# A change to a kernel

A Trainium2 kernel in raw Bass. Each change is traced through the code before it is run; then its result is given, and at the end why.

## The inputs

From the reference program:

~~~python
D_MODEL = 1024
BATCH = 1
SEQ = 512
DEPTH = 2
RMS_EPS = 1e-6
NEG_INF = -1e30
Q_BLOCK = 128
GLA_HEADS = 4
GLA_DK = 64
GLA_DV = 128
GLA_GATE_RANK = 16
GLA_TAU = 16.0
GLA_CHUNK = 64
DSA_HEADS = 4
DSA_HEAD_DIM = 64
IDX_HEADS = 8
IDX_DIM = 32
DSA_TOPK = 256
MLA_HEADS = 4
MLA_Q_RANK = 192
MLA_KV_RANK = 128
MLA_NOPE_DIM = 64
MLA_ROPE_DIM = 32
MLA_V_DIM = 64
MLA_QK_DIM = MLA_NOPE_DIM + MLA_ROPE_DIM
ROPE_THETA = 10000.0
D_FF = 4 * D_MODEL
GLA_WIDTH = GLA_HEADS * GLA_DV
DSA_WIDTH = DSA_HEADS * DSA_HEAD_DIM
MLA_WIDTH = MLA_HEADS * MLA_V_DIM
D_MIX = GLA_WIDTH + DSA_WIDTH + MLA_WIDTH
IN_SPLITS = (
    GLA_HEADS * GLA_DK,
    GLA_HEADS * GLA_DK,
    GLA_WIDTH,
    GLA_WIDTH,
    GLA_GATE_RANK,
    DSA_WIDTH,
    DSA_WIDTH,
    DSA_WIDTH,
    IDX_HEADS * IDX_DIM,
    IDX_DIM,
    IDX_HEADS,
    MLA_Q_RANK,
    MLA_KV_RANK,
    MLA_ROPE_DIM,
)
D_IN = sum(IN_SPLITS)
kernel_name = "hybrid_gla_dsa_mla_parallel_heads"
def setup_inputs(seed: int = 0) -> dict:
    key = jax.random.key(seed)
    ks = jax.random.split(key, 24)
    f32 = jnp.float32
    def dense(k, shape, fan_in, scale=1.0):
        return jax.random.normal(k, shape, f32) * (scale * fan_in ** -0.5)
    def gain(k, shape):
        return 1.0 + 0.02 * jax.random.normal(k, shape, f32)
    res_scale = (2 * DEPTH) ** -0.5
    return {
        "x": jax.random.normal(ks[0], (BATCH, SEQ, D_MODEL), f32),
        "attn_norm": gain(ks[1], (DEPTH, D_MODEL)),
        "w_in": dense(ks[2], (DEPTH, D_MODEL, D_IN), D_MODEL),
        "gla_gate_up": dense(ks[3], (DEPTH, GLA_GATE_RANK, GLA_HEADS * GLA_DK), GLA_GATE_RANK),
        "gla_gate_bias": 0.1 * jax.random.normal(ks[4], (DEPTH, GLA_HEADS * GLA_DK), f32),
        "gla_out_norm": gain(ks[5], (DEPTH, GLA_HEADS, GLA_DV)),
        "dsa_q_norm": gain(ks[6], (DEPTH, DSA_HEAD_DIM)),
        "dsa_k_norm": gain(ks[7], (DEPTH, DSA_HEAD_DIM)),
        "dsa_out_norm": gain(ks[8], (DEPTH, DSA_HEADS, DSA_HEAD_DIM)),
        "mla_q_latent_norm": gain(ks[9], (DEPTH, MLA_Q_RANK)),
        "mla_kv_latent_norm": gain(ks[10], (DEPTH, MLA_KV_RANK)),
        "mla_w_uq": dense(ks[11], (DEPTH, MLA_Q_RANK, MLA_HEADS * MLA_QK_DIM), MLA_Q_RANK),
        "mla_w_ukv": dense(ks[12], (DEPTH, MLA_KV_RANK, MLA_HEADS * (MLA_NOPE_DIM + MLA_V_DIM)), MLA_KV_RANK),
        "mla_q_norm": gain(ks[13], (DEPTH, MLA_QK_DIM)),
        "mla_k_norm": gain(ks[14], (DEPTH, MLA_QK_DIM)),
        "mla_out_norm": gain(ks[15], (DEPTH, MLA_HEADS, MLA_V_DIM)),
        "w_out": dense(ks[16], (DEPTH, D_MIX, D_MODEL), D_MIX, res_scale),
        "mlp_norm": gain(ks[17], (DEPTH, D_MODEL)),
        "w_up": dense(ks[18], (DEPTH, D_MODEL, D_FF), D_MODEL),
        "w_down": dense(ks[19], (DEPTH, D_FF, D_MODEL), D_FF, res_scale),
    }
def setup_inputs(seed=0):
    import zlib
    import numpy as np
    out = dict(_drawn_inputs(seed))
    spreads = {}
    factors = {'gla_gate_bias': 3.843,
     'gla_out_norm': 6.698,
     'dsa_q_norm': 6.673,
     'dsa_k_norm': 6.726,
     'dsa_out_norm': 6.32,
     'mla_q_latent_norm': 7.266,
     'mla_kv_latent_norm': 4.711,
     'mla_q_norm': 6.879,
     'mla_k_norm': 7.346,
     'mla_out_norm': 5.911,
     'mlp_norm': 3.119}
    for name, (base, spread) in spreads.items():
        noise = np.random.default_rng([zlib.crc32(name.encode()), seed]).standard_normal(out[name].shape)
        drawn = base * np.exp(spread * noise) if base else spread * noise
        out[name] = __import__('jax').numpy.asarray(drawn.astype(out[name].dtype))
    for name, factor in factors.items():
        out[name] = (out[name] * factor).astype(out[name].dtype)
    return out
~~~

## The kernel

This version passes the check below. Parts that the changes do not touch are left out, as marked.

~~~python
from contextlib import ExitStack
import numpy as np
import concourse.bass as bass
from concourse import mybir
F32 = mybir.dt.float32
F32R = mybir.dt.float32r
ALU = mybir.AluOpType
ACT = mybir.ActivationFunctionType
P = 128
T = 512
D = 1024
KB = D // P
TB = T // P
DEPTH = 2
D_FF = 4096
EPS = 1e-6
NEG = -1e30
TAKEN = -3e38
GLA_H, GLA_DK, GLA_DV, RANK, TAU, CHUNK = 4, 64, 128, 16, 16.0, 64
H, DH = 4, 64
IDX_H, IDX_D = 8, 32
MIXED = [0, 1, 6, 7, 2, 3, 4, 5]
MIX_OF = [("gla", 0), ("gla", 1), ("out", 0), ("out", 1), ("gla", 2), ("gla", 3), ("out", 2), ("out", 3), ("out", 4)]
TOPK = min(256, T // 4)
SEL_AT = {1: 0, 2: 2 * P, 3: 5 * P, 4: 9 * P}
Q_RANK, KV_RANK, NOPE, ROPE = 192, 128, 64, 32
QK = NOPE + ROPE
NCHUNK = T // CHUNK
_WIDTHS = [256, 256, 512, 512, RANK, 256, 256, 256, IDX_H * IDX_D, IDX_D, IDX_H, Q_RANK, KV_RANK, ROPE]
_C = np.concatenate([[0], np.cumsum(_WIDTHS)]).tolist()
GQ, GK, GV, GG, GLR, DQ, DK, DV, IQ, IK, IW, CQ, CKV, KR, D_IN = _C
UNITS = ["iq0", "iq1", "small", "dv", "dv", "dv", "cq", "ckv", "dq0", "dq1", "dk0", "dk1",
         "gq0", "gq1", "gk0", "gk1", "gg0", "gg1", "gg2", "gg3", "gv", "gv", "gv", "gv"]
N_IN = len(UNITS)
N_OUT = KB
GROUPS = D_FF // (8 * P)
N_MLP = GROUPS * 16
# ... lines 38 to 44 stand in the diff
    0, 8, 16, 18, 22, 23, 24, 26, 28, 29, 30, 31, 33)
W_GATE = 40
W_UQ = W_GATE + 256
W_UK = W_UQ + 2 * H * P
W_UV = W_UK + H * NOPE
N_PAR = W_UV + H * DH
C_ID = 0
C_BLK = C_ID + P
C_ROT = C_BLK + P
C_EPS = C_ROT + ROPE
C_GM = C_EPS + 1
C_CAUSAL = C_GM + P
C_SCAN = C_CAUSAL + T
C_COS = C_SCAN + T
N_CONST = C_COS + T
class Sem:
    def __init__(self, ctx, nc, name, per, start=0):
        self.sem = ctx.enter_context(nc.semaphore(name))
        self.per, self.start = per, start
    def at(self, layer, k):
        return self.sem, layer * self.per + (self.start + k + 1)
N_ATT = 2 * H * TB
LEAD, LAG, PLANES = 3, 2, 4
PAIR = 2 * TB
SCORE_SLOT = {2: 1}
OUT_SLOT = {1: 0, 6: 1}
STAT_SLOT = {j + 2 + half: 2 * pr + half for j, pr in OUT_SLOT.items() for half in range(2)}
CHOSEN_SLOT = {2: 1, 4: 2, 5: 3}
GATE_SLOT = {6: 0, 7: 1, 27: 2, 28: 3}
N_MLA = H * TB
TURNING = [f"lg{j}" for j in range(LEAD)]
for _j in range(N_MLA):
    TURNING += [f"lg{_j + LEAD}"] if _j + LEAD < N_MLA else []
    TURNING += [f"gs{2 * SCORE_SLOT[_j] + i}" for i in range(2)] if _j in SCORE_SLOT else []
    TURNING += [f"gst{STAT_SLOT[_j]}"] if _j in STAT_SLOT else []
PAIR_LEAD = 4
TAIL = []
for _j in range(N_MLA - PAIR_LEAD, N_ATT):
    if _j % 2 == 0 and _j + PAIR_LEAD < N_ATT:
        TAIL += [(f"lg{i}", (3, 7, 2, 6)[i % 4]) for i in (_j + PAIR_LEAD, _j + PAIR_LEAD + 1)]
    if _j % PAIR == LAG + 3:
        TAIL += [(f"aost{_j // PAIR - 1}", 6)]
TAIL += [("aost3", 7), ("aost4", 3)]
LATE, SOON = slice(0, P), slice(P, T)
def part_of(j):
    pr, r = divmod(j % N_MLA, 2 * TB)
    qb, hp = divmod(r, 2)
    return pr, (TB - 1 - qb if j >= N_ATT - PAIR else qb), hp
USES = (
    [("iq0", 0), ("iq1", 1), ("small", 2), ("xstat", 3), ("rcol", 3),
     ("dv0", 4), ("dv1", 5), ("dv2", 6), ("dv3", 7), ("cq", 1), ("glr", 6)]
    + [(f"rel{i}", 2 + i % 4) for i in range(3 * IDX_H)]
    + [("ckv", 0), ("gz0", 6), ("gz1", 7), ("dq0", 1), ("cqst", 6), ("ckvst", 7)]
    + [("dq1", 0), ("dqst0", 2), ("mq0", 4), ("dk0", 1), ("mqst0", 6)]
    + [("dqst1", 3), ("mq1", 5), ("dk1", 0), ("mqst1", 7), ("dkst0", 2), ("mq2", 4)]
    + [("gq0", 1), ("mqst2", 6), ("dkst1", 3), ("mq3", 5)]
    + [("gq1", 0), ("mqst3", 7), ("krot", 2), ("mk0", 4)]
    + [("gk0", 1), ("mkst0", 6), ("mk1", 5), ("gk1", 0), ("mkst1", 7), ("mv0", 4)]
    + [("gg0", 1), ("mv1", 5), ("gg1", 0), ("gg2", 1), ("ketr0", 2), ("ketr1", 3), ("gg3", 0)]
    + [("gv0", 4), ("gv1", 5), ("gv2", 6), ("gv3", 7)]
    + [("gs0", 0), ("gs1", 1)] + [(name, (2, 3, 6)[i % 3]) for i, name in enumerate(TURNING)]
    + [("inc00", 4), ("inc01", 5), ("inc10", 7), ("inc11", 1)]
    + [(f"go{h}", 7 * (h % 2)) for h in range(GLA_H)]
    + [(f"pt{j}", 4 + j % 2) for j in range(N_ATT)]
    + [(f"ao{b}", 1 - b % 2) for b in range(5)]
    + TAIL
    + [(f"out{d}", 4 + d % 2) for d in range(KB)] + [("mstat", 6)]
)
NO_FILL = ("ao0", "ao1", "ao2", "ao3", "ao4")
class Banks:
    def __init__(self, ctx, nc):
        self.place, self.per, self.fills = {}, [0] * 8, [0] * 8
# ... lines 117 to 144 left out
def build_trunk(nc, x_in, stream, params, consts, out):
    with ExitStack() as ctx:
# ... lines 147 to 238 left out
        raw_loaded = [ctx.enter_context(nc.semaphore(f"raw_loaded{i}")) for i in range(2)]
# ... lines 240 to 242 left out
        hi_ready = S("hi_ready", N_UNIT)
        lo_ready = S("lo_ready", N_UNIT, start=2)
# ... lines 245 to 287 left out
        def unit_done(l, u):
            if u >= N_IN:
                return B.filled(l, f"out{u - N_IN}")
# ... lines 291 to 306 left out
        def _(sp):
            sp.dma_start(raw[:, 0, 0:T], stream[0][:, 0:T]).then_inc(half_loaded, 16)
            sp.dma_start(raw[:, 0, T:2 * T], stream[0][:, T:2 * T]).then_inc(raw_loaded[0], 16)
            for d in (2, 4, 6, 7):
                sp.dma_start(x[:, d], x_in[:, d]).then_inc(x_loaded[d], 16)
            sp.dma_start(raw[:, 1], stream[1]).then_inc(raw_loaded[1], 16)
            with sp.Fori(1, DEPTH * N_UNIT // 2) as i:
                for s in range(2):
                    sp.wait_ge(lo_ready.sem, 2 * i + (s + 1))
                    sp.dma_start(raw[:, s], stream[2 * i + s]).then_inc(raw_loaded[s], 16)
# ... lines 317 to 324 left out
        def _(pool):
# ... lines 326 to 340 left out
            for l in range(DEPTH):
# ... lines 342 to 350 left out
                pool.wait_ge(*lo_ready.at(l, POOL_LOW[0] + AHEAD - 1))
                for u in POOL_LOW:
                    pool.wait_ge(*hi_ready.at(l, u + AHEAD))
                    pool.tensor_tensor(wl[:, u % 2], raw[:, u % 2], wh[:, u % 2], ALU.subtract)\
                        .then_inc(lo_ready.sem, 1)
# ... lines 356 to 379 left out
        def _(pe):
            def weights_ready(l, u):
                pe.wait_ge(*lo_ready.at(l, u))
            def n_block(k):
                return slice(k * P, (k + 1) * P)
            def feature_unit(l, u, name, act_h, act_l, order=range(KB), before=None):
# ... lines 386 to 391 left out
                for n, k in enumerate(order):
                    if before is not None:
                        before(k)
# ... lines 395 to 435 left out
            for l in range(DEPTH):
# ... lines 437 to 444 left out
                def unit(u, before=None):
                    feature_unit(l, u, UNITS[u], xgh, xgl, before=before)
# ... lines 447 to 464 left out
                    name = f"mk{pr}"
                    pe.wait_ge(*nrs_used.at(l, 1))
                    pe.wait_ge(*B.vacant(l, name))
                    c = W_UK + pr * 2 * NOPE
                    pe.matmul(B[name][:], par[:, c:c + 2 * NOPE], ckvn[:], start=True, stop=True)\
                        .then_inc(*B.on_fill(name))
                def mla_k_stat(pr):
                    name = f"mkst{pr}"
                    pe.wait_ge(*nsq_ready.at(l, norm_index(name)))
                    pe.wait_ge(*krsq_ready.at(l, 0))
                    pe.wait_ge(*B.vacant(l, name))
                    pe.matmul(B[name][:], blk, sq_of(name), start=True, stop=False)
                    pe.matmul(B[name][:], turn_rows[:], cqn[:, 1], start=False, stop=True)\
                        .then_inc(*B.on_fill(name))
                def mla_v(i):
                    name = f"mv{i}"
                    pe.wait_ge(*B.vacant(l, name))
                    vcols = par[:, W_UV:N_PAR]
                    for j in range(2):
                        tb = 2 * i + j
                        m = pe.matmul(B[name][:, j * 256:(j + 1) * 256], ckvn[:, tb * P:(tb + 1) * P], vcols,
                                      start=True, stop=True)
                    m.then_inc(*B.on_fill(name))
                pe.wait_ge(*dn_freed[0].at(l, -1))
                alone(pe)
                unit(0, before=x_part)
                pe.wait_ge(*dn_freed[1].at(l, -1))
                alone(pe)
                unit(1)
                unit(2)
                total("xstat", 0)
                def column_factor():
                    pe.wait_ge(*rb_ready.at(l, 0))
                    pe.wait_ge(*B.vacant(l, "rcol"))
                    for tb in range(TB):
                        m = pe.transpose(B["rcol"][:, tb * P:(tb + 1) * P], rb[:, tb * P:(tb + 1) * P], ident)
                    m.then_inc(*B.on_fill("rcol"))
                token_units(l, 3, DV_BLOCKS, DVW, "dv", between=column_factor)
                pe.wait_ge(*B.freed(l, "iq1"))
                pe.wait_ge(*ik_ready.at(l, 3))
                def relevance(g):
                    for i in range(4 * g, 4 * g + 4):
                        pe.wait_ge(*B.vacant(l, f"rel{i}"))
                    for i in range(4 * g, 4 * g + 4):
                        qb, h = REL[i]
                        n = (qb + 1) * P
                        r = slice(32 * (h % 4), 32 * (h % 4) + 32)
                        pe.matmul(B[f"rel{i}"][:, 0:n], iqT[r, h // 4, qb * P:(qb + 1) * P], ikr[r, 0:n],
                                  start=True, stop=True).then_inc(*B.on_fill(f"rel{i}"))
                def midway(g):
                    return lambda k: relevance(g) if k == KB // 2 else None
                unit(6, before=midway(0))
                pe.wait_ge(*B.freed(l, "dv1"))
                pe.wait_ge(*B.freed(l, "dv3"))
                pe.wait_ge(*B.vacant(l, "glr"))
                for tb in range(TB):
                    m = pe.transpose(B["glr"][0:RANK, tb * P:(tb + 1) * P],
                                     dvt[:, tb, DVW - RANK:DVW], ident)
                m.then_inc(*B.on_fill("glr"))
                relevance(1)
                unit(7, before=midway(2))
                pe.wait_ge(*B.freed(l, "glr"))
                for pr in range(2):
                    pe.wait_ge(*B.vacant(l, f"gz{pr}"))
                    pe.matmul(B[f"gz{pr}"][:], par[:, W_GATE + pr * P:W_GATE + (pr + 1) * P], glrs[:],
                              start=True, stop=True).then_inc(*B.on_fill(f"gz{pr}"))
                relevance(3)
                unit(8, before=midway(4))
                pe.wait_ge(*nsq_ready.at(l, 0))
                pe.wait_ge(*B.vacant(l, "cqst"))
                pe.wait_ge(*rows_ready.at(0, 4))
                pe.matmul(B["cqst"][:], ones[:], sqb[:, 0], start=True, stop=False)
# ... lines 537 to 543 stand in the diff
                mla_q_stat(0)
                stat(l, "dqst1", blk, sq_of("dqst1"))
                mla_q(1)
                unit(11)
                mla_q_stat(1)
                stat(l, "dkst0", blk, sq_of("dkst0"))
                mla_q(2)
                unit(12)
                mla_q_stat(2)
                stat(l, "dkst1", blk, sq_of("dkst1"))
                mla_q(3)
                unit(13)
                mla_q_stat(3)
                pe.wait_ge(*krg_ready.at(l, 0))
                pe.wait_ge(*B.vacant(l, "krot"))
                alone(pe)
                pe.matmul(B["krot"][QK:P], con[64:QK, C_ROT:C_ROT + ROPE], kT[64:QK, 2],
                          start=True, stop=True, tile_position=(64, QK)).then_inc(*B.on_fill("krot"))
                mla_k(0)
                unit(14)
                mla_k_stat(0)
                mla_k(1)
                unit(15)
                mla_k_stat(1)
                mla_v(0)
                unit(16)
                mla_v(1)
                unit(17)
                unit(18)
                for pr in range(2):
                    pe.wait_ge(*kend_ready.at(l, pr))
                    pe.wait_ge(*B.vacant(l, f"ketr{pr}"))
                    for tb in range(TB):
                        m = pe.transpose(B[f"ketr{pr}"][:, tb * P:(tb + 1) * P],
                                         tf[:, pr, tb * P:(tb + 1) * P], ident)
                    m.then_inc(*B.on_fill(f"ketr{pr}"))
                unit(19)
                token_units(l, 20, [(0, 2), (2, 4), (4, 6), (6, 8)], GLA_H * GLA_DV, "gv")
                pe.wait_ge(*B.freed(l, "gq1"))
                pe.wait_ge(*B.freed(l, "gk1"))
                def gla_scores(pr):
                    for hp in range(2):
                        pe.wait_ge(*B.vacant(l, f"gs{2 * pr + hp}"))
                    alone(pe)
                    for c in range(NCHUNK):
                        r = slice(CHUNK * (c % 2), CHUNK * (c % 2) + CHUNK)
                        keys = slice(c * CHUNK, (c + 1) * CHUNK)
                        for hp in range(2):
                            h, k = 2 * pr + hp, slice(GLA_DK * hp, GLA_DK * hp + GLA_DK)
                            m = pe.matmul(B[f"gs{h}"][r, c // 2 * CHUNK:(c // 2 + 1) * CHUNK],
                                          kinv[k, pr, keys], gqp[k, h, keys], start=True, stop=True)
                            if c == NCHUNK - 1:
                                m.then_inc(*B.on_fill(f"gs{h}"))
                def gla_out(pr):
                    pair = slice(2 * pr, 2 * pr + 2)
                    for hp in range(2):
                        pe.wait_ge(*B.freed(l, f"gs{2 * pr + hp}"))
                    pe.wait_ge(*B.freed(l, f"inc{pr}1"))
                    for half in range(2):
                        name = f"go{2 * pr + half}"
                        pe.wait_ge(*B.vacant(l, name))
                        out_c = by_chunk(B[name][:])
                        for t in range(TB // 2):
                            tb = TB // 2 * half + t
                            for hp in range(2):
                                h = 2 * pr + hp
                                pe.matmul(out_c[:, 2 * t:2 * t + 2, hp], gvt[:, tb, h * GLA_DV:(h + 1) * GLA_DV],
                                          sct[:, hp, tb].rearrange("p (c q) -> p c q", c=2),
                                          start=(hp == 0), stop=False)
                            for c in (2 * tb, 2 * tb + 1):
                                if c == 0:
                                    continue
# ... lines 616 to 645 left out
                    name = f"ao{j // PAIR if j < N_ATT - 2 else 4}"
                    if j % PAIR == 0 or j == N_ATT - 2:
                        pe.wait_ge(*B.vacant(l, name))
                    pe.wait_ge(*B.freed(l, f"pt{j}"))
                    pe.wait_ge(*B.freed(l, f"pt{j + 1}"))
                    v = vm if j < N_MLA else dvt
                    for kb in range(qb + 1):
                        for hp in range(2):
                            h = 2 * pr + hp
                            m = pe.matmul(B[name][hp * 64:(hp + 1) * 64, qb * P:(qb + 1) * P],
                                          v[:, kb, h * DH:(h + 1) * DH], probs_t(j + hp)[:, kb * P:(kb + 1) * P],
                                          start=(kb == 0), stop=(kb == qb))
                            if kb == qb:
                                m.then_inc(weighed.sem, 1)
                pe.wait_ge(*nrs_used.at(l, norm_index("mkst1")))
                pe.wait_ge(*B.freed(l, "mv1"))
                FIRST_OUT = {N_ATT - 1: (0, 3), N_ATT: (3, 5)}
                def first_out(d, n0, n1):
                    s, name = (N_IN + d) % 2, f"out{d}"
                    if n0 == 0:
                        weights_ready(l, N_IN + d)
                        pe.wait_ge(*B.vacant(l, name))
                    for n in range(n0, n1):
                        k = MIXED[n]
                        pe.wait_ge(*mix_ready.at(l, n if n < KB - 1 else KB))
                        wk_h, wk_l = wh[:, s, n_block(k)], wl[:, s, n_block(k)]
                        pe.matmul(B[name][:], wk_l, xgh[:, k], start=(n == 0), stop=False)
                        pe.matmul(B[name][:], wk_h, xgh[:, k], start=False, stop=False)
                        m = pe.matmul(B[name][:], wk_h, xgl[:, k], start=False, stop=(n == KB - 1))
                    if n1 == KB:
                        m.then_inc(*B.on_fill(name))
                gla_scores(0)
                for j in range(LEAD):
                    logits(j)
                def increments(pr):
                    for half in range(2):
                        name = f"inc{pr}{half}"
                        pe.wait_ge(*B.vacant(l, name))
                        for c in range(4 * half, min(4 * half + 4, NCHUNK - 1)):
                            for hp in range(2):
                                h = 2 * pr + hp
                                m = pe.matmul(B[name][hp * 64:(hp + 1) * 64, (c % 4) * P:(c % 4 + 1) * P],
                                              ke[:, c % 2, c // 2, h * GLA_DK:(h + 1) * GLA_DK],
                                              gvt[:, c // 2, h * GLA_DV:(h + 1) * GLA_DV], start=True, stop=True)
                        m.then_inc(*B.on_fill(name))
                for tb in range(TB):
                    pe.wait_ge(*B.freed(l, f"gv{tb}"))
                pe.wait_ge(*B.freed(l, "ketr1"))
                increments(0)
                for j in range(N_ATT + LAG):
                    if j + LEAD < N_MLA:
                        logits(j + LEAD)
                    if j in SCORE_SLOT:
                        gla_scores(SCORE_SLOT[j])
                    if j < N_ATT:
                        turn(j)
                    if j == 0:
                        increments(1)
                    if j in STAT_SLOT:
                        h = STAT_SLOT[j]
                        stat(l, f"gst{h}", ones[:], sq_of(f"gst{h}"))
                    if j % PAIR == LAG + 3 and j > PAIR:
                        b = j // PAIR - 1
                        stat(l, f"aost{b}", blk, sq_of(f"aost{b}"))
                    if j in OUT_SLOT:
                        gla_out(OUT_SLOT[j])
                    if j >= LAG and (j - LAG) % 2 == 1:
                        weigh_pair(j - LAG - 1)
                    if j % 2 == 0 and N_MLA <= j + PAIR_LEAD < N_ATT:
                        logits_pair(j + PAIR_LEAD)
                    if j in FIRST_OUT:
                        first_out(0, *FIRST_OUT[j])
# ... lines 718 to 726 stand in the diff
                    for w in waits:
                        pe.wait_ge(*w)
                    for k in range(KB):
                        if before is not None:
                            before(k)
                        pe.matmul(B.t[s][:], wl[:, s, n_block(k)], src_h[:, k], start=(k == 0), stop=False)
                        pe.matmul(B.t[s][:], wh[:, s, n_block(k)], src_h[:, k], start=False, stop=False)
                        m = pe.matmul(B.t[s][:], wh[:, s, n_block(k)], src_l[:, k], start=False, stop=(k == KB - 1))
                    m.then_inc(filled.sem, 1)
                def up_group(g, before=None):
                    with pe.Fori(0, 4) as p:
                        for s in range(2):
                            mlp_unit(s, [(lo_ready.sem, l * N_UNIT + g * 16 + p * 2 + (N_IN + N_OUT + s + 3)),
                                         (up_freed[s].sem, l * 16 + g * 4 + p + 1),
                                         (dn_freed[s].sem, l * 16 + g * 4 + 1)],
                                     xmh, xml, up_filled[s], before if s == 0 else None)
                def down_group(g):
                    def hidden_part(k):
                        if k == 0:
                            pe.wait_ge(hl_ready.sem, l * 32 + g * 8 + (KB - 2 + 2))
                        if k >= KB - 2:
                            pe.wait_ge(hl_ready.sem, l * 32 + g * 8 + (k + 3))
                    with pe.Fori(0, 4) as p:
                        for s in range(2):
                            mlp_unit(s, [(lo_ready.sem, l * N_UNIT + g * 16 + p * 2 + (N_IN + N_OUT + 8 + s + 3)),
                                         (up_freed[s].sem, l * 16 + g * 4 + 5),
                                         (dn_freed[s].sem, l * 16 + g * 4 + p + 1)],
                                     hh, hl, dn_filled[s], hidden_part if s == 0 else None)
                def gained_part(k):
                    if k == 0:
                        pe.wait_ge(*xl_ready.at(l, 2 * KB - 3))
                    if k >= KB - 2:
                        pe.wait_ge(*xl_ready.at(l, KB + k))
                alone(pe)
                up_group(0, gained_part)
                total("mstat", 1)
                alone(pe)
                down_group(0)
                with pe.Fori(1, GROUPS) as g:
                    up_group(g)
                    down_group(g)
        @block.scalar
        def _(act):
            act.dma_start(par[:, 0:W_GATE], params[0][:, 0:W_GATE]).then_inc(gains_loaded, 16)
            for d in (0, 1, 3, 5):
                act.dma_start(x[:, d], x_in[:, d]).then_inc(x_loaded[d], 16)
            act.wait_ge(*ones_ready.at(0, 0))
            def split(s, loads):
                act.wait_ge(raw_loaded[s], 16 * loads)
                act.activation(wh[:, s], raw[:, s], ACT.Copy).then_inc(hi_ready.sem, 1)
            act.preload_act_table_set("natural_log_exp_and_others")
            def gained_high(k, dst, g):
                act.activation(dst[:, k], x[:, k], ACT.Copy, scale=gain(g + k)).then_inc(xh_ready.sem, 1)
            def squared(l, half, k):
                if k >= 2:
                    act.wait_ge(*sq_summed.at(l, half * KB + k - 2))
                act.activation(sqb[:, k % 2], x[:, k], ACT.Square).then_inc(sq_ready.sem, 1)
            def gained(l, half, k, dst, g):
                gained_high(k, dst, g)
                squared(l, half, k)
            def opening_squares(first, last):
                for k in range(first, last):
                    act.activation(opening_square(k), x[:, k], ACT.Square).then_inc(sq_ready.sem, 1)
            act.wait_ge(half_loaded, 16)
            act.activation(wh[:, 0, 0:T], raw[:, 0, 0:T], ACT.Copy).then_inc(half_high.sem, 1)
            act.wait_ge(gains_loaded, 16)
            for k in range(KB):
                if k == 1:
                    act.wait_ge(raw_loaded[0], 16)
                    act.activation(wh[:, 0, T:2 * T], raw[:, 0, T:2 * T], ACT.Copy).then_inc(hi_ready.sem, 1)
                act.wait_ge(x_loaded[k], 16)
                gained_high(k, xgh, G_ATTN)
# ... lines 799 to 804 left out
            for l in range(DEPTH):
# ... lines 806 to 810 left out
                def next_unit(u):
                    act.wait_ge(*unit_done(l, u))
                    split(u % 2, l * (N_UNIT // 2) + ((u + AHEAD) // 2 + 1))
# ... lines 814 to 959 left out
                for u in range(N_IN):
# ... lines 961 to 1014 left out
                for d in range(KB):
                    next_unit(N_IN + d)
# ... lines 1017 to 1037 left out
                for d in range(KB - AHEAD if final else KB):
# ... lines 1039 to 1045 left out
        def _(vec):
            for sem in (lo_ready, xl_ready, nrs_ready, nrs_used, weighed, hl_ready, *up_freed, *dn_freed):
# ... lines 1048 to 1055 left out
            def low_part(s, hi_wait):
                vec.wait_ge(*hi_wait)
                vec.tensor_tensor(wl[:, s], raw[:, s], wh[:, s], ALU.subtract).then_inc(lo_ready.sem, 1)
# ... lines 1059 to 1076 left out
            for k in range(KB):
                if k == 1:
                    low_half(slice(T, 2 * T), hi_ready.at(0, 0), lo_ready)
                vec.wait_ge(x_loaded[k], 16)
                gained_low(0, 0, k, xgh, xgl, G_ATTN)
            low_part(1, hi_ready.at(0, 1))
            for k in range(4):
                sum_square(k)
            low_part(0, hi_ready.at(0, 2))
            for k in range(4, KB):
                sum_square(k)
            for l in range(DEPTH):
# ... lines 1089 to 1279 left out
                for u in range(N_IN):
                    if u not in POOL_LOW and (l, u) != (0, 0):
                        low_part(u % 2, hi_ready.at(l, u + AHEAD))
# ... lines 1283 to 1297 left out
                                      src.unsqueeze(2).to_broadcast([P, TB, 2, CHUNK]),
                                      m.unsqueeze(1).to_broadcast([P, TB, 2, CHUNK]), ALU.mult)\
                        .then_inc(*B.on_read(f"gs{h}"))
                def normed(i):
                    return tf if i < 2 else e1
                def mix_half(i):
                    f = use_factor(f"gst{i}")
                    vec.tensor_tensor(normed(i)[:, i % 2], B[f"go{i}"][:], f, ALU.mult).then_inc(*B.on_read(f"go{i}"))
                    vec.wait_ge(*B.freed(l, f"go{i}"))
                    vec.sem_inc(nrs_used.sem, 1)
                def gate(h):
                    vec.wait_ge(*gg_ready.at(l, h))
                    src = normed(h)[:].rearrange("p a (c h q) -> p a c h q", c=4, h=2)[:, :, :, h % 2]
                    vec.scalar_tensor_tensor(gated[:, h % 2].rearrange("p (a c q) -> p a c q", a=2, c=4), src,
                                             gain(G_GLA + h), gg[:, h].rearrange("p (a c q) -> p a c q", a=2, c=4),
                                             ALU.mult, ALU.mult).then_inc(mixf_ready.sem, 1)
                def mix(j, name, bank, g):
                    f = use_factor(name)
                    vec.scalar_tensor_tensor(tf[:, j % 2], B[bank][:], gain(g), f, ALU.mult, ALU.mult)\
                        .then_inc(*B.on_read(bank))
                    vec.wait_ge(*B.freed(l, bank))
                    vec.sem_inc(mixf_ready.sem, 1)
                    vec.sem_inc(nrs_used.sem, 1)
                def mix_low(kind, i, cols=slice(0, T)):
                    n = MIX_OF.index((kind, i))
                    k = MIXED[min(n, KB - 1)]
                    vec.wait_ge(*mixh_ready.at(l, n))
                    src = gated if kind == "gla" else tf
                    vec.tensor_tensor(xgl[:, k, cols], src[:, i % 2, cols], xgh[:, k, cols], ALU.subtract)\
                        .then_inc(mix_ready.sem, 1)
                def mix_last(j, name, bank, cols):
                    f = use_factor(name)
                    vec.scalar_tensor_tensor(tf[:, j % 2, cols], B[bank][:, cols], gain(G_DSA + 1), f[:, cols],
                                             ALU.mult, ALU.mult).then_inc(*B.on_read(bank))
                    vec.wait_ge(*B.freed(l, bank))
                    vec.sem_inc(mixf_ready.sem, 1)
                    vec.sem_inc(nrs_used.sem, 1)
                def mask_max(j):
                    qb = part_of(j)[1]
                    n = (qb + 1) * P
                    scale = (QK if j < N_MLA else DH) ** -0.5
                    mask = scores_of(qb) if j >= N_MLA and qb >= 1 else causal(qb)
                    vec.wait_ge(*B.filled(l, f"lg{j}"))
                    if j >= PLANES:
                        vec.wait_ge(*B.filled(l, f"pt{j - PLANES}"))
                    alone(vec)
                    vec.tensor_tensor_reduce(probs(j, n), B[f"lg{j}"][:, 0:n], mask, -scale, 3.4e38,
                                             ALU.add, ALU.min, nb[:, j:j + 1]).then_inc(*B.on_read(f"lg{j}"))
                def normalise(j):
                    n = (part_of(j)[1] + 1) * P
                    vec.wait_ge(*p_ready.at(l, j))
                    link(vec.reciprocal(rinv[:, j:j + 1], rsum[:, j:j + 1]))
                    vec.tensor_scalar(probs(j, n), probs(j, n), rinv[:, j:j + 1], None, ALU.mult)\
                        .then_inc(pn_ready.sem, 1)
                def out_mix(b):
                    mix(b, f"aost{b}", f"ao{b}", (G_MLA if b < 2 else G_DSA) + b % 2)
                for j in range(LEAD):
                    mask_max(j)
                def states(pr, half):
                    name = f"inc{pr}{half}"
                    vec.wait_ge(*B.filled(l, name))
                    for c in range(4 * half, min(4 * half + 4, NCHUNK - 1)):
                        inc = B[name][:, (c % 4) * P:(c % 4 + 1) * P]
                        if c == 0:
                            op = vec.tensor_copy(st[:, 1, pr], inc)
                        else:
                            op = vec.scalar_tensor_tensor(st[:, c + 1, pr], st[:, c, pr],
                                                          e1[:, pr, c * CHUNK + CHUNK - 1:c * CHUNK + CHUNK], inc,
                                                          ALU.mult, ALU.add)
                        if c % 4 == 3 or c == NCHUNK - 2:
                            op.then_inc(*B.on_read(name))
                            vec.wait_ge(*B.freed(l, name))
                        else:
                            link(op)
                normalise(0)
                states(0, 0)
                masked_scores(1)
                states(0, 1)
                masked_scores(0)
                for j in range(N_ATT):
                    if j + 1 < N_ATT:
                        normalise(j + 1)
                    if j - 1 in SCORE_SLOT:
                        for h in range(2 * SCORE_SLOT[j - 1], 2 * SCORE_SLOT[j - 1] + 2):
                            masked_scores(h)
                    if j + LEAD < N_ATT:
                        mask_max(j + LEAD)
                    if j < 2:
# ... lines 1386 to 1391 stand in the diff
                        gate(GATE_SLOT[j])
                    if j - 2 in GATE_SLOT:
                        mix_low("gla", GATE_SLOT[j - 2])
                    if j % PAIR == LAG + 5 and j > PAIR:
                        out_mix(j // PAIR - 1)
                    if j % PAIR == 1 and j > 2 * PAIR:
                        mix_low("out", j // PAIR - 2)
                mix_low("out", 2)
                mix_last(3, "aost3", "ao3", SOON)
# ... lines 1401 to 1407 stand in the diff
                    vec.tensor_tensor(x[:, d], x[:, d], B[f"out{d}"][:], ALU.add).then_inc(*B.on_read(f"out{d}"))
                    gained_low(l, 1, d, xmh, xml, G_MLP)
                def hidden_group(g):
                    with vec.Fori(0, 4) as p:
                        for s in range(2):
                            vec.wait_ge(hh_ready.sem, l * 32 + g * 8 + p * 2 + (s + 1))
                            vec.tensor_tensor(sqb[:, s], tf[:, s], tf[:, s], ALU.mult).then_inc(hid_ready.sem, 1)
                            vec.wait_ge(hid_ready.sem, l * 32 + g * 8 + p * 2 + (s + 1))
                            vec.tensor_tensor(hl[:, p * 2 + s], sqb[:, s], hh[:, p * 2 + s], ALU.subtract)\
                                .then_inc(hl_ready.sem, 1)
                            low_part(s, (hi_ready.sem, l * N_UNIT + g * 16 + p * 2 + (N_IN + N_OUT + AHEAD + 1 + s)))
                def share(g, p, s, lows=True):
                    vec.wait_ge(dn_filled[s].sem, l * 16 + g * 4 + p + 1)
                    vec.wait_ge(x_ready.sem, l * 32 + g * 8 + p * 2 + (7 + s))
                    vec.tensor_tensor(rsb[:, s], B.t[s][:], rb[:], ALU.mult).then_inc(dn_freed[s].sem, 1)
                    if lows:
                        low_part(s, (hi_ready.sem, l * N_UNIT + g * 16 + p * 2 + (N_IN + N_OUT + 8 + AHEAD + 1 + s)))
                vec.wait_ge(*sq_summed.at(l, 2 * KB - 1))
                alone(vec)
                hidden_group(0)
                vec.wait_ge(*B.filled(l, "mstat"))
                vec.tensor_scalar(rb[:], B["mstat"][:], 1.0 / D, EPS, ALU.mult, ALU.add).then_inc(*B.on_read("mstat"))
                vec.wait_ge(*B.freed(l, "mstat"))
                vec.reciprocal(rb[:], rb[:]).then_inc(rb_ready.sem, 1)
                vec.wait_ge(*rb_ready.at(l, 1))
                alone(vec)
                with vec.Fori(0, 4) as p:
                    for s in range(2):
                        share(0, p, s)
                with vec.Fori(1, GROUPS - 1) as g:
                    hidden_group(g)
                    with vec.Fori(0, 4) as p:
                        for s in range(2):
                            share(g, p, s)
                hidden_group(GROUPS - 1)
                if l < DEPTH - 1:
                    vec.wait_ge(par_loaded, 16 * l + 32)
                    for d in range(KB):
                        share(GROUPS - 1, d // 2, d % 2)
                        if d >= 1:
                            gained_low(l + 1, 0, d - 1, xgh, xgl, G_ATTN)
                    gained_low(l + 1, 0, KB - 1, xgh, xgl, G_ATTN)
                else:
                    for d in range(KB):
                        share(GROUPS - 1, d // 2, d % 2, lows=d < KB - AHEAD)
                    vec.wait_ge(*dn_freed[1].at(l, GROUPS * 4 - 1))
                    vec.tensor_tensor(x[:, KB - 1], x[:, KB - 1], rsb[:, 1], ALU.add).then_inc(last_added, 1)
                assert links[0] <= VEC_LINKS
                vec.sem_inc(vec_chain.sem, VEC_LINKS - links[0])
def weight_stream(w_in, w_out, w_up, w_down):
    cols = {"iq": IQ, "dq": DQ, "dk": DK, "gq": GQ, "gk": GK, "gg": GG}
    def blocks(w, rows, columns):
        part = w[rows[0]:rows[1]][:, columns]
        return part.reshape(-1, P, part.shape[1]).transpose(1, 0, 2).reshape(P, -1)
    stream = np.zeros((DEPTH * N_UNIT, P, 1024), w_in.dtype)
    for l in range(DEPTH):
        n = l * N_UNIT
        token = 0
        for u, name in enumerate(UNITS):
            rows = (0, D)
            if name == "small":
                c = np.r_[CQ + P:CQ + Q_RANK, IK:IK + IDX_D, KR:KR + ROPE]
            elif name == "cq":
                c = np.r_[CQ:CQ + P]
            elif name == "ckv":
                c = np.r_[CKV:CKV + KV_RANK]
            elif name == "dv":
                a, b = DV_BLOCKS[u - 3]
                rows, c = (a * P, b * P), np.r_[DV:DV + H * DH, IW:IW + IDX_H, GLR:GLR + RANK]
            elif name == "gv":
                rows, c = (2 * (u - 20) * P, 2 * (u - 19) * P), np.r_[GV:GV + GLA_H * GLA_DV]
# ... lines 1479 to 1483 left out
        n += N_IN
# ... lines 1485 to 1558 left out
~~~

## The check

Each version is built for the chip and then run in the instruction-level simulator with its race detector on. The run must end, and the outputs must be finite and agree with the reference within bounds. A version can fail by a data race, a semaphore race, a deadlock, NaN or inf, wrong values, a read of memory that it has not written, or a refusal by the build. The simulator fills memory that was never written with NaN and refuses most reads of bytes that still belong to an earlier tile.

## Change 1, to the kernel above

~~~diff
--- before.py
+++ after.py
@@ -38,7 +38,7 @@
 N_UNIT = N_IN + N_OUT + N_MLP
 AHEAD = 2
 WARM = 16
-POOL_LOW = range(6, N_IN)
+POOL_LOW = range(6, N_IN - 1)
 DVW = H * DH + IDX_H + RANK
 DV_BLOCKS = [(0, 3), (3, 6), (6, 8)]
 G_ATTN, G_MLP, G_BIAS, G_GLA, G_DQ, G_DK, G_DSA, G_QLAT, G_KVLAT, G_MQ, G_MK, G_MLA, G_MKN = (
@@ -537,7 +537,8 @@
                 pe.matmul(B["cqst"][:], low_rows[:], lnb[:], start=False, stop=True)\
                     .then_inc(*B.on_fill("cqst"))
                 stat(l, "ckvst", ones[:], sq_of("ckvst"))
-                unit(9, before=midway(5))
+                relevance(5)
+                unit(9)
                 stat(l, "dqst0", blk, sq_of("dqst0"))
                 mla_q(0)
                 unit(10)
@@ -718,9 +719,9 @@
                 stat(l, "aost3", blk, sq_of("aost3"), cols=SOON)
                 first_out(0, 5, KB - 1)
                 stat(l, "aost4", blk, sq_of("aost4"), cols=LATE)
-                first_out(1, 0, 5)
+                first_out(1, 0, 3)
                 first_out(0, KB - 1, KB)
-                first_out(1, 5, KB)
+                first_out(1, 3, KB)
                 for d in range(2, KB):
                     feature_unit(l, N_IN + d, f"out{d}", xgh, xgl, order=MIXED)
                 def mlp_unit(s, waits, src_h, src_l, filled, before=None):
@@ -1386,6 +1387,9 @@
                         states(1, j)
                     if j in CHOSEN_SLOT:
                         chosen(CHOSEN_SLOT[j])
+                    if j == 14:
+                        vec.wait_ge(raw_loaded[0], 16 * (l * (N_UNIT // 2) + (N_IN + AHEAD) // 2 + 1))
+                        low_part(1, hi_ready.at(l, N_IN + 1))
                     if j - 1 in STAT_SLOT:
                         mix_half(STAT_SLOT[j - 1])
                     if j in GATE_SLOT:
@@ -1401,7 +1405,6 @@
                 mix_low("out", 3, SOON)
                 mix_last(4, "aost4", "ao4", LATE)
                 mix_low("out", 4, LATE)
-                vec.wait_ge(*lo_ready.at(l, N_IN + AHEAD - 1))
                 for d in range(KB):
                     low_part(d % 2, hi_ready.at(l, N_IN + d + AHEAD))
                     vec.wait_ge(*B.filled(l, f"out{d}"))
~~~

### Trace

1. The hunks, in order.
 - `POOL_LOW` goes from `range(6, N_IN)` to `range(6, N_IN - 1)`. It governs Pool's low loop and the Vector test `if u not in POOL_LOW`, so it touches `wl`, `raw`, `wh`, `lo_ready` and `hi_ready`.
 - `relevance(5)` runs before `unit(9)` instead of inside it. It touches `rel20` to `rel23` and the bank of `dq1`.
 - `first_out(1, ...)` is cut at 3 instead of 5, touching banks 4 and 5, `mix_ready` and `xgh`/`xgl`.
 - At `j == 14`, Vector gains a wait on `raw_loaded[0]` and a `low_part(1, hi_ready.at(l, N_IN + 1))`.
 - The Vector wait `lo_ready.at(l, N_IN + AHEAD - 1)` before the out loop is removed.

2. Constants. `UNITS` has 12 + 8 + 4 = 24 names, so `N_IN` = 24. `GROUPS` = 4096/1024 = 4, `N_MLP` = 64, `N_OUT` = 8, `N_UNIT` = 96. `lo_ready` has `start=2`, so `lo_ready.at(0, k)` is k + 3: unit 23 gives 26, unit 24 gives 27, unit 25 gives 28, unit 26 gives 29. `hi_ready.at(0, k)` has the default start and is k + 1: unit 24 gives 25, unit 25 gives 26.

3. Pool loop, before and after. Trip u handles unit u + 2. Before: u = 6 to 23, units 8 to 25. After: u = 6 to 22, units 8 to 24. The first trip is still guarded by `pool.wait_ge(*lo_ready.at(l, POOL_LOW[0] + AHEAD - 1))`, which is unit 7 at value 10, the last Vector increment before the handover. A middle trip, u = 14, handles unit 16 in slot 0. The last trip, u = 22, waits `hi_ready` >= 25 and lifts `lo_ready` to 27.

4. Does Vector's unit loop leave unit 25 alone? The unchanged lines are `for u in range(N_IN):`, `if u not in POOL_LOW and (l, u) != (0, 0):`, `low_part(u % 2, hi_ready.at(l, u + AHEAD))`. Trips 1 to 5 give units 3 to 7 and trips 6 to 22 are skipped. Trip 23 was skipped before and now is not, since 23 is outside `range(6, 23)`. It issues `low_part(1, hi_ready.at(l, 25))`. Unit 25's low part is therefore made here, and again by the new call at `j == 14`. Each adds 1 to `lo_ready`.

5. Is the trip-23 increment ordered after Pool's for unit 24? `low_part` waits only for `hi_ready` >= 26. That is ACT's `split` of unit 25, which follows `act.wait_ge(*unit_done(l, 23))`. PE's unit 23 needs `weights_ready(l, 23)`, `lo_ready` >= 26, and does not need unit 24's low part. Pool's subtract for unit 24 waits for `hi_ready` >= 25 and then runs on its own queue. ACT having passed unit 25 says nothing about Pool having completed unit 24. The engines have independent instruction streams that synchronize only through semaphores (the Trainium skill, "Trainium Architecture — The Big Picture"). Thus from 26, the increments of Pool (unit 24) and Vector (unit 25) are unordered.

6. Which wait can confuse them? SP's loop has `sp.wait_ge(lo_ready.sem, 2 * i + (s + 1))` before the load of unit 2i + s. For i = 13, s = 0 it waits for 27 and then loads unit 26 into `raw[:, 0]`. It is meant to follow Pool's read of unit 24 there. Vector's early increment can supply the 27 instead. Different increments can meet one wait. PE's `weights_ready(l, 24)` also waits for 27. By time Pool probably finishes first, because PE's last gv unit separates the two splits, but duration gives no ordering edge.

7. Do other Vector instructions before trip 23 supply that edge? The printed part of the trip begins with the low part. The other lines of the unit loop are partly left out, so a wait there cannot be excluded. The new `vec.wait_ge(raw_loaded[0], 16 * (l * 48 + 14))` would be such an edge, since load 14 of slot 0 is unit 26 and its issue needed 27. It stands at `j == 14`, after the trip-23 increment, so it closes only the second call.

8. Does the second call hang? At l = 0 it waits for 224 on `raw_loaded[0]`, units 0, 2, ..., 26, and unit 26's load needs only `lo_ready` >= 27. `hi_ready` >= 26 was already met. Neither wait depends on later Vector work, so no deadlock arises here.

9. What does the second call read? After trip 23 `lo_ready` is 28. SP's trip i = 13, s = 1 waits for exactly 28 and starts `raw[:, 1] <- stream[27]`. At `j == 14` Vector reads `raw[:, 1]` again. Nothing there waits for `raw_loaded[1]`, and the DMA does not wait for this read. So the read races with the DMA, or subtracts `wh` of unit 25 from `raw` of unit 27 and puts a wrong low part in `wl[:, 1]`.

10. What does the surplus increment release? The count becomes 29, unit 26's number, before unit 26's low part exists. SP's wait at i = 14, s = 0 is for 29, so unit 28 may be loaded over unit 26 in `raw[:, 0]` while ACT has yet to split it after `out0`. PE's wait for unit 26 is met early too. Every later count is one too high, and layer 1 adds another.

11. Removed wait. It once joined Vector to Pool's last increment, before `low_part(0, hi_ready.at(l, 26))`. With one unit-25 low part on Vector after the `raw_loaded[0]` wait, the join would be that wait. This removal is not itself the fault.

12. `relevance(5)` earlier. It covers i = 20 to 23 on banks 2 + i % 4 = 2, 3, 4, 5, while `dq1` is in bank 0. Each waits `B.vacant`. Their uses stand before `dqst0` (bank 2) and `mq0` (bank 4) in `USES`, and PE still issues them in that order. `REL` and the consumer's order are left out; no printed line closes a cycle.

13. `first_out(1, 0, 3)` then `first_out(1, 3, KB)`. `n0 == 0` still takes the vacancy wait, n = 0 still has `start`, and n = 7 still has `stop` and the increment. n = 3 and 4 are issued after `first_out(0, 7, 8)`, with their `mix_ready` waits. `out0` is in bank 4 and `out1` in bank 5, so the two groups do not disturb each other's written bits. This closes.

14. Weighing. The tuple `POOL_LOW` drives two loops, and shrinking it hands unit 25 to Vector in addition to the explicit call. First met is the trip-23 increment of `lo_ready`, unordered with Pool's and able to meet SP's wait for 27. Later come the race on `raw[:, 1]` at `j == 14` and the excess count. The later faults do not depend on the hidden lines of step 7, so a data race is the second candidate. The forecast is failure, with a semaphore race first.

Verdict before the run: it fails with a semaphore race (chance of passing: 3 in 100).

### Result

The version failed with a semaphore race.

~~~text
SemaphoreRace: DVE (I-6406) increments semaphore 134:lo_ready from 27 to 28 and is not ordered after SP (I-8355)'s wait for it >= 27, which can be met by Pool (I-210) (incremented it to 27) and also by this update: on hardware the wait may pass after either.
~~~

## Trying a fix

Steps 4 to 6 found this. DVE's update from 27 to 28 is Vector's trip-23 low part of unit 25, Pool's update to 27 is unit 24's, and SP's wait for >= 27 guards unit 26's load. Only the later call at `j == 14` should make unit 25's low part.

~~~diff
--- before.py
+++ after.py
@@ -1280,5 +1280,5 @@
                 done = 0
                 for u in range(N_IN):
-                    if u not in POOL_LOW and (l, u) != (0, 0):
+                    if u < N_IN - 1 and u not in POOL_LOW and (l, u) != (0, 0):
                         low_part(u % 2, hi_ready.at(l, u + AHEAD))
                     evacuations(u)
~~~

Trip 23 no longer makes a low part, so each unit increments `lo_ready` once and `raw[:, 1]` is read only before unit 27's load. The call at `j == 14` follows unit 26's load, hence SP's wait for 27 and Pool's update to 27, which also covers PE's wait for 27. No cycle shows: unit 25 is first needed in `first_out(1, 0, 3)`. The left-out lines and the other reordered hunks remain the risk. Chance of passing: 88 in 100.

The patched version passed the check.

The run confirms that one low part of unit 25, behind the `raw_loaded[0]` wait, passes; nothing was run on a chip. The patch cures the fault and gives up no part of the change. No hunk was tested alone. The forecast's "`raw[:, 1]` is read only before unit 27's load" holds for unit 25's low part alone: unit 27 and later odd units are read there too.

## Why change 1 failed

The deciding rule is that of a wait for at least a count: an increment which it did not count is safe when it is ordered after the wait, or after the increments that the wait counted. Trip 23's had neither edge. Before the change, Pool made both low parts in turn on its own queue.

A chip could be harmed: an early pass would let SP overwrite `raw[:, 0]` while Pool may be reading it.

The trace in hindsight. The forecast was right. Steps 4 to 6 decided it, and they hold. Step 7 rested on left-out lines of the unit loop; the message settles that no edge there orders the update. Step 6's remark that Pool probably finishes first is a guess about time. Step 14 calls `POOL_LOW` a tuple; it is a `range`, which changes nothing in the argument. The second read in step 9 and the surplus increment in step 10 were not run apart from the first fault; the patched version has neither, since it keeps the `j == 14` call as unit 25's one low part. Its pass agrees with step 7 on the edge that this call has, and with steps 8 and 11. The edits of steps 12 and 13 remain in the patched version, so the simulator accepts them there.

To carry over. When a range that divides work between two engines is shortened, evaluate every test that uses it, including the complement, before adding an explicit call for the moved item. Then check that the moved increment is ordered after each wait that the other engine's previous increment meets, or after the increments that the wait counts.
